# GLA stage: PSUM bank layout, tile placement of the key, state and output products, and their semaphores

A Trainium2 kernel in raw Bass, reviewed for correctness before it was run.

## The reference

~~~python
import math
import jax, jax.numpy as jnp
from jax import lax
import numpy as np
D_MODEL = 1024
BATCH = 1
SEQ = 1024
DEPTH = 2
A_HEADS = 8
A_HEAD_DIM = 64
A_WIDTH = A_HEADS * A_HEAD_DIM
IDX_HEADS = 8
IDX_DIM = 64
TOPK_MAX = 256
Q_BLOCK = 128
REL_BUCKETS = 32
REL_MAX_DIST = 128
B_HEADS = 4
B_KEY_DIM = 64
B_VAL_DIM = 128
B_KEY_WIDTH = B_HEADS * B_KEY_DIM
B_VAL_WIDTH = B_HEADS * B_VAL_DIM
GATE_RANK = 16
GATE_NORMALIZER = 16.0
GLA_CHUNK = 64
LRU_WIDTH = D_MODEL
LRU_BLOCKS = 4
LRU_BLOCK_DIM = LRU_WIDTH // LRU_BLOCKS
CONV_WIDTH = 4
LRU_C = 8.0
EPS = 1e-6
N_EVEN = (DEPTH + 1) // 2
N_ODD = DEPTH // 2
EVEN_SPLIT_SIZES = (
    A_WIDTH, A_WIDTH, A_WIDTH, A_WIDTH,
    IDX_HEADS * IDX_DIM, IDX_DIM, IDX_HEADS,
    B_KEY_WIDTH, B_KEY_WIDTH, B_VAL_WIDTH,
    B_VAL_WIDTH, GATE_RANK,
)
EVEN_IN = sum(EVEN_SPLIT_SIZES)
MIX_WIDTH_EVEN = A_WIDTH + B_VAL_WIDTH
kernel_name = "hybrid_dsa_gla_rglru_sandwich"
def split_points(sizes):
    pts, acc = [], 0
    for sz in sizes[:-1]:
        acc += sz
        pts.append(acc)
    return pts
def rmsnorm(x, w):
    xf = x.astype(jnp.float32)
    y = xf * lax.rsqrt(jnp.mean(xf * xf, axis=-1, keepdims=True) + EPS)
    return (y * w.astype(jnp.float32)).astype(x.dtype)
def t5_bucket(rel):
    n = jnp.maximum(rel, 0)
    max_exact = REL_BUCKETS // 2
    nf = jnp.maximum(n, 1).astype(jnp.float32)
    large = max_exact + (jnp.log(nf / max_exact) / math.log(REL_MAX_DIST / max_exact)
                         * (REL_BUCKETS - max_exact)).astype(jnp.int32)
    large = jnp.minimum(large, REL_BUCKETS - 1)
    return jnp.where(n < max_exact, n, large)
def dsa_attention(q, k, v, q_idx, k_idx, w_idx, rel_table):
    b, s, h, dh = q.shape
    topk = min(TOPK_MAX, s // 4)
    nblk = s // Q_BLOCK
    key_pos = jnp.arange(s)
    def to_blocks(t):
        return jnp.moveaxis(t.reshape(b, nblk, Q_BLOCK, *t.shape[2:]), 1, 0)
    def block_fn(args):
        qb, qib, wb, blk = args
        q_pos = blk * Q_BLOCK + jnp.arange(Q_BLOCK)
        causal = key_pos[None, :] <= q_pos[:, None]
        il = jnp.einsum('bthd,bsd->bths', qib, k_idx).astype(jnp.float32) * IDX_DIM ** -0.5
        score = jnp.einsum('bth,bths->bts', wb.astype(jnp.float32), jax.nn.relu(il))
        score = jnp.where(causal[None], score, -jnp.inf)
        _, idx = lax.top_k(score, topk)
        valid = idx <= q_pos[None, :, None]
        k_sel = jax.vmap(lambda kk, ii: kk[ii])(k, idx)
        v_sel = jax.vmap(lambda vv, ii: vv[ii])(v, idx)
        bias = rel_table[t5_bucket(q_pos[None, :, None] - idx)].astype(jnp.float32)
        logits = jnp.einsum('bthd,btkhd->bthk', qb, k_sel).astype(jnp.float32) * dh ** -0.5
        logits = logits + jnp.moveaxis(bias, -1, -2)
        logits = jnp.where(valid[:, :, None, :], logits, -jnp.inf)
        p = jax.nn.softmax(logits, axis=-1).astype(v.dtype)
        return jnp.einsum('bthk,btkhd->bthd', p, v_sel)
    outs = lax.map(block_fn, (to_blocks(q), to_blocks(q_idx), to_blocks(w_idx),
                              jnp.arange(nblk)))
    return jnp.moveaxis(outs, 0, 1).reshape(b, s, h, dh)
def gla_chunked(q, k, v, log_a):
    b, s, h, dk = q.shape
    dv = v.shape[-1]
    c = GLA_CHUNK
    n = s // c
    f32 = jnp.float32
    def chunk(t):
        return t.astype(f32).reshape(b, n, c, h, t.shape[-1])
    qc = chunk(q) * dk ** -0.5
    kc, vc, gc = chunk(k), chunk(v), chunk(log_a)
    G = jnp.cumsum(gc, axis=2)
    G_last = G[:, :, -1:]
    q_dec = qc * jnp.exp(G)
    k_dec = kc * jnp.exp(-G)
    k_tail = kc * jnp.exp(G_last - G)
    A = jnp.einsum('bnihd,bnjhd->bnhij', q_dec, k_dec)
    mask = jnp.tril(jnp.ones((c, c), dtype=bool))
    A = jnp.where(mask, A, 0.0)
    o_intra = jnp.einsum('bnhij,bnjhv->bnihv', A, vc)
    chunk_state = jnp.einsum('bnjhd,bnjhv->bnhdv', k_tail, vc)
    decay = jnp.exp(G_last[:, :, 0])
    def step(S, inp):
        d, u = inp
        return d[..., None] * S + u, S
    S0 = jnp.zeros((b, h, dk, dv), f32)
    _, S_prev = lax.scan(step, S0, (jnp.moveaxis(decay, 1, 0), jnp.moveaxis(chunk_state, 1, 0)))
    S_prev = jnp.moveaxis(S_prev, 0, 1)
    o_inter = jnp.einsum('bnihd,bnhdv->bnihv', q_dec, S_prev)
    return (o_intra + o_inter).reshape(b, s, h, dv)
def head_rmsnorm(o):
    of = o.astype(jnp.float32)
    return of * lax.rsqrt(jnp.mean(of * of, axis=-1, keepdims=True) + EPS)
def causal_dwconv(x, w, bias):
    s = x.shape[1]
    xp = jnp.pad(x, ((0, 0), (CONV_WIDTH - 1, 0), (0, 0)))
    y = xp[:, 0:s] * w[0]
    for j in range(1, CONV_WIDTH):
        y = y + xp[:, j:j + s] * w[j]
    return y + bias
def rglru(x, w_a, b_a, w_x, b_x, lam):
    b, s, w = x.shape
    xb = x.reshape(b, s, LRU_BLOCKS, LRU_BLOCK_DIM)
    r = jax.nn.sigmoid((jnp.einsum('bsnd,nde->bsne', xb, w_a).reshape(b, s, w) + b_a).astype(jnp.float32))
    i = jax.nn.sigmoid((jnp.einsum('bsnd,nde->bsne', xb, w_x).reshape(b, s, w) + b_x).astype(jnp.float32))
    log_a = -LRU_C * r * jax.nn.softplus(-lam.astype(jnp.float32))
    a = jnp.exp(log_a)
    mult = jnp.sqrt(-jnp.expm1(2.0 * log_a))
    u = mult * (i * x.astype(jnp.float32))
    def combine(e1, e2):
        a1, b1 = e1
        a2, b2 = e2
        return a1 * a2, a2 * b1 + b2
    _, hs = lax.associative_scan(combine, (a, u), axis=1)
    return hs.astype(x.dtype)
def setup_inputs(seed: int = 0) -> dict:
    key = jax.random.key(seed)
    ks = jax.random.split(key, 20)
    f32 = jnp.float32
    def nrm(k, shape, scale):
        return jax.random.normal(k, shape, f32) * scale
    u = jax.random.uniform(ks[16], (N_ODD, LRU_WIDTH), f32, 0.9, 0.999)
    a0 = u ** (1.0 / LRU_C)
    return {
        'x': nrm(ks[0], (BATCH, SEQ, D_MODEL), 1.0),
        'rel_bias': nrm(ks[1], (REL_BUCKETS, A_HEADS), 0.2),
        'pre_norm': 1.0 + nrm(ks[2], (DEPTH, D_MODEL), 0.05),
        'post_norm': 1.0 + nrm(ks[3], (DEPTH, D_MODEL), 0.05),
        'even_w_in': nrm(ks[4], (N_EVEN, D_MODEL, EVEN_IN), D_MODEL ** -0.5),
        'even_gate_w2': nrm(ks[5], (N_EVEN, GATE_RANK, B_KEY_WIDTH), GATE_RANK ** -0.5),
        'even_gate_b2': nrm(ks[6], (N_EVEN, B_KEY_WIDTH), 0.1),
        'even_w_out': nrm(ks[7], (N_EVEN, MIX_WIDTH_EVEN, D_MODEL), MIX_WIDTH_EVEN ** -0.5),
        'odd_w_in': nrm(ks[8], (N_ODD, D_MODEL, 2 * LRU_WIDTH), D_MODEL ** -0.5),
        'odd_conv_w': nrm(ks[9], (N_ODD, CONV_WIDTH, LRU_WIDTH), CONV_WIDTH ** -0.5),
        'odd_conv_b': nrm(ks[10], (N_ODD, LRU_WIDTH), 0.02),
        'odd_w_a': nrm(ks[11], (N_ODD, LRU_BLOCKS, LRU_BLOCK_DIM, LRU_BLOCK_DIM), LRU_BLOCK_DIM ** -0.5),
        'odd_b_a': nrm(ks[12], (N_ODD, LRU_WIDTH), 0.02),
        'odd_w_x': nrm(ks[13], (N_ODD, LRU_BLOCKS, LRU_BLOCK_DIM, LRU_BLOCK_DIM), LRU_BLOCK_DIM ** -0.5),
        'odd_b_x': nrm(ks[14], (N_ODD, LRU_WIDTH), 0.02),
        'odd_lambda': jnp.log(a0) - jnp.log1p(-a0),
        'odd_w_out': nrm(ks[15], (N_ODD, LRU_WIDTH, D_MODEL), LRU_WIDTH ** -0.5),
    }
def reference(x, rel_bias, pre_norm, post_norm, even_w_in, even_gate_w2, even_gate_b2,
              even_w_out, odd_w_in, odd_conv_w, odd_conv_b, odd_w_a, odd_b_a, odd_w_x,
              odd_b_x, odd_lambda, odd_w_out):
    b, s, _ = x.shape
    even_pts = split_points(EVEN_SPLIT_SIZES)
    for layer in range(DEPTH):
        h = rmsnorm(x, pre_norm[layer])
        if layer % 2 == 0:
            e = layer // 2
            proj = h @ even_w_in[e]
            (aq, ak, av, ag, iq, ik, iw, bq, bk, bv, bg, blr) = jnp.split(proj, even_pts, axis=-1)
            a_out = dsa_attention(
                aq.reshape(b, s, A_HEADS, A_HEAD_DIM),
                ak.reshape(b, s, A_HEADS, A_HEAD_DIM),
                av.reshape(b, s, A_HEADS, A_HEAD_DIM),
                iq.reshape(b, s, IDX_HEADS, IDX_DIM), ik,
                iw * IDX_HEADS ** -0.5, rel_bias)
            a_out = a_out.reshape(b, s, A_WIDTH) * jax.nn.silu(ag)
            gate_logit = (blr @ even_gate_w2[e] + even_gate_b2[e]).astype(jnp.float32)
            log_a = jax.nn.log_sigmoid(gate_logit) / GATE_NORMALIZER
            g_out = gla_chunked(
                bq.reshape(b, s, B_HEADS, B_KEY_DIM),
                bk.reshape(b, s, B_HEADS, B_KEY_DIM),
                bv.reshape(b, s, B_HEADS, B_VAL_DIM),
                log_a.reshape(b, s, B_HEADS, B_KEY_DIM))
            g_out = head_rmsnorm(g_out).reshape(b, s, B_VAL_WIDTH).astype(x.dtype) * jax.nn.silu(bg)
            mix = jnp.concatenate([a_out, g_out], axis=-1) @ even_w_out[e]
        else:
            o = layer // 2
            proj = h @ odd_w_in[o]
            xr, g = jnp.split(proj, [LRU_WIDTH], axis=-1)
            xr = causal_dwconv(xr, odd_conv_w[o], odd_conv_b[o])
            hr = rglru(xr, odd_w_a[o], odd_b_a[o], odd_w_x[o], odd_b_x[o], odd_lambda[o])
            mix = (hr * jax.nn.silu(g)) @ odd_w_out[o]
        x = x + rmsnorm(mix, post_norm[layer])
    return x
_drawn_inputs = setup_inputs
def setup_inputs(seed=0):
    import zlib
    import numpy as np
    out = dict(_drawn_inputs(seed))
    spreads = {}
    factors = {'rel_bias': 3.087, 'odd_b_a': 22.387, 'odd_b_x': 8.0}
    for name, (base, spread) in spreads.items():
        noise = np.random.default_rng([zlib.crc32(name.encode()), seed]).standard_normal(out[name].shape)
        drawn = base * np.exp(spread * noise) if base else spread * noise
        out[name] = __import__('jax').numpy.asarray(drawn.astype(out[name].dtype))
    for name, factor in factors.items():
        out[name] = (out[name] * factor).astype(out[name].dtype)
    return out
~~~

## The kernel before

This version passed the check below.

Parts that the change does not touch are left out, as marked.

~~~python
from contextlib import ExitStack, contextmanager
from itertools import zip_longest
import numpy as np
import concourse.bass as bass
from concourse import mybir
F32 = mybir.dt.float32
F32R = mybir.dt.float32r
BF16 = mybir.dt.bfloat16
I32 = mybir.dt.int32
ALU = mybir.AluOpType
ACT = mybir.ActivationFunctionType
P = 128
T = 1024
D = 1024
NT = T // P
KD = D // P
HALF = 512
A_HEADS, A_DIM = 8, 64
PAIRS = A_HEADS // 2
TOPK = 256
B_HEADS, B_KEY, B_VAL = 4, 64, 128
CHUNK = 64
NCH = T // CHUNK
RANK = 16
BUCKETS, MAX_DIST = 32, 128
NEAR = 2 * P
LRU_BLOCKS = 4
EPS = 1e-6
LRU_C = 8.0
NEG = -3.0e38
AQ, AK, AV, AG = 0, 512, 1024, 1536
IQ, IK, BQ, BV, BG, BLR = 2048, 2560, 2632, 3144, 3656, 4168
IW_BLR_AT = 96
QBS = list(range(TOPK // P, NT))
GROUPS = ([2, 5, 7], [3, 4, 6])
COL = {qb: n for n, qb in enumerate(GROUPS[0] + GROUPS[1])}
BITS = 31
LOGIT_SCALE = (A_DIM ** -0.5, 1.0)
def pieces(w):
    return (1, w) if w <= HALF else (2, w // 2)
class Tally:
    def __init__(self, sem):
        self.sem, self.n = sem, 0
    def __call__(self, ins, by=1):
        ins.then_inc(self.sem, by)
        self.n = self.n + by
        return ins
# ... lines 48 to 56 left out
def build(nc, x, rel_bias, pre_norm, post_norm, even_w_in, even_gate_w2, gate_b2, even_w_out,
          odd_w_in, odd_channels, odd_w_a, odd_w_x, odd_w_out, near_buckets, out):
    ctx = ExitStack()
    KB = 1024
    BASE = 16512
# ... lines 62 to 65 left out
    def dram(name, shape):
        return nc.dram_tensor(name, shape, F32).ap()
    def sem(name):
        return ctx.enter_context(nc.semaphore(name))
# ... lines 70 to 115 left out
    SM = R1 + 62 * KB + 256
# ... lines 117 to 192 left out
    ps = ctx.enter_context(nc.psum_tensor("ps", [P, 8, HALF], F32))
# ... lines 194 to 201 left out
    C_AV, C_BV, C_BQK, C_AG, C_BG, C_PAIR, C_WOE, C_ODD, C_WOO = 4, 8, 12, 16, 20, 24, 32, 40, 56
    BQK_ORDER = (0, 2, 1, 3)
    def dst_slot(c):
        return c % 4 if c < C_BQK else c % 2
    N_IQ = C_AV + 1
    FIRST = [(c, hf) for hf in range(2) for c in range(N_IQ)]
    PRODUCTS = [("first", q) for q in range(2 * N_IQ)] + [("iw",)]
# ... lines 209 to 213 left out
    BY_DVE = ("first", "iw", "pair")
# ... lines 215 to 231 left out
    def before_in_slot(c):
        return c - 4 if c < C_BQK else (c - 4 if c < C_BQK + 2 else c - 2)
    def gla_at(t):
        turned = 7 * t // 4 + 1
        return turned, turned + 1, min(turned + 3, 15)
    INDEXED = []
# ... lines 238 to 271 left out
    row_in, units_begun = sem("row_in"), sem("units_begun")
    ms_hi, ms_lo, mix_full, post_rms, post_done, x1_ready = (sem(n) for n in ("ms_hi", "ms_lo", "mix_full", "post_rms", "post_done", "x1_ready"))
    x1_in, x1_out = [sem("x1_in0"), sem("x1_in1")], [sem("x1_out0"), sem("x1_out1")]
    rms1_ready, h1_ready, h1_turned, h1h_done, h1l_done = (sem(n) for n in ("rms1_ready", "h1_ready", "h1_turned", "h1h_done", "h1l_done"))
    par_in, lam_1, lam_3 = sem("par_in"), sem("lam_1"), sem("lam_3")
    gw_in, gw_hi, gw_lo, gw_used = sem("gw_in"), sem("gw_hi"), sem("gw_lo"), sem("gw_used")
    xr_ready, conv_done, xch_done, xcl_done = sem("xr_ready"), sem("conv_done"), sem("xch_done"), sem("xcl_done")
    odd_full, xr_pad, sgg_done, silu_g_done = sem("odd_full"), sem("xr_pad"), sem("sgg_done"), sem("silu_g_done")
    input_gated, recurred = sem("input_gated"), sem("recurred")
    gate_full, gate_sig, decay_done, tanh_done, ratio_done, mult_done, y_done = (
        sem(n) for n in ("gate_full", "gate_sig", "decay_done", "tanh_done", "ratio_done", "mult_done", "y_done"))
    x2_in, o2_out = [sem("x2_in0"), sem("x2_in1")], [sem("o2_out0"), sem("o2_out1")]
    ys_hi, ys_lo, mix2_full, post2_rms, post2_done, x2_ready = (sem(n) for n in ("ys_hi", "ys_lo", "mix2_full", "post2_rms", "post2_done", "x2_ready"))
    dve_step, act_step, pool_step, pe_step = sem("dve_step"), sem("act_step"), sem("pool_step"), sem("pe_step")
    ODD_SEQ = [(0, 0), (0, 1), (1, 0), (1, 1), (0, 2), (0, 3), (2, 0), (2, 1),
               (1, 2), (1, 3), (3, 0), (3, 1), (2, 2), (2, 3), (3, 2), (3, 3)]
    ODD_HALVES = [(0, 0), (1, 0), (0, 1), (1, 1)] + [(i, hf) for i in range(2, len(ODD_SEQ)) for hf in range(2)]
    ODD_BANK = [0, 1, 6, 7]
    W2_BANK = [2, 4, 0, 6]
    def odd_half(n, m, hf):
        return ODD_HALVES.index((ODD_SEQ.index((n, m)), hf))
    def evictions(i):
        conv = sum(ODD_SEQ[c][1] < 2 for c, hf in ODD_HALVES[:i + 1])
        return conv, i + 1 - conv
    S_BANK = [2, 4]
    IX_BANK = [2, 4, 6]
    TURN_BANK = [1, 6]
    def PAIR_BANK(p, f):
        return 7 if (p, f) == (0, 1) else 0
    def keys(qb):
        return max(NEAR, (qb + 1) * P)
    NW = PAIRS * NT
    BLOCKS, blocks_of = [], []
    for n in range(NW):
        qb = n % NT
        blocks_of.append([])
        for first in range(0, qb + 1, 4):
            blocks_of[-1].append(len(BLOCKS))
            BLOCKS.append((n, first, min(4, qb + 1 - first)))
    def buffer_of(n, e):
        return 2 * e + n % 2
    def column_of(n, e):
        return n % 2 * 2 + e
    B_PIECES = [(j, hf) for hf in range(2) for j in range(KD // 2)]
    def pieces_at(a):
        return (2 * (a - 28), 2 * (a - 28) + 1) if 28 <= a < 28 + len(B_PIECES) // 2 else (None, None)
    parts = [(p, f, part) for p in range(PAIRS) for f in range(4) for part in range(4)][8:]
    FILLERS, ended = [], {}
    for a, count in enumerate([4, 4, 2, 2, 2, 2, 4, 4] + [2] * 16):
# ... lines 321 to 328 left out
    def _(sp):
# ... lines 330 to 372 left out
        def store_gla(t):
            sp.wait_ge(o_out, t + 1)
            sp.dma_start(gla_d[t * P:(t + 1) * P, :], g_st[:, t % 2, :]).then_inc(gla_out[t % 2], 16)
        for c in range(C_AG, C_PAIR):
            for hf in range(2):
# ... lines 378 to 384 left out
        def load_near(p):
            for e in range(2):
                if p >= 2:
                    sp.wait_ge(near_ready, 2 * ((p - 2) * NT + NT - 1) + e + 1)
                sp.dma_start(near[:, p % 2 * 2 + e, :], bass.AP(tensor=bias_d.tensor, offset=(2 * p + e) * P * 3 * P + P - 1,
                                                                ap=[[3 * P - 1, P], [1, NEAR]])).then_inc(near_in[p % 2 * 2 + e], 16)
        sp.wait_ge(bias_out, 16)
        sp.wait_ge(proj_full, nth_product("pair", 0, 0) + 1)
# ... lines 393 to 403 left out
        load_raw(C_PAIR + 3)
        sp.wait_ge(o_out, NT)
        for hf in range(2):
            sp.wait_ge(gate_out[hf], 16 * KD)
# ... lines 408 to 485 left out
    def _(pool):
        def low(c):
# ... lines 488 to 497 left out
            else:
                s = dst_slot(c)
                pool.tensor_tensor(wL[:, s, :, :], raw[:, c % 2, :, :], wH[:, s, :, :].bitcast(F32), ALU.subtract).then_inc(w_lo, 1)
        pool.memset(ident[:, :], 0.0).then_inc(pool_step, 1)
        pool.memset(epst, EPS).then_inc(const_done, 1)
        pool.memset(onet, 1.0).then_inc(const_done, 1)
# ... lines 504 to 527 left out
        pool.wait_ge(mask_low, 2)
        pool.tensor_copy(nearm[:, 0, P:NEAR], mask_of(0)).then_inc(near_base, 1)
        pool.tensor_copy(nearm[:, 1, :], mask_of(1)).then_inc(near_base, 1)
        for c in range(8, C_BQK + 2):
# ... lines 532 to 535 left out
        pool.wait_ge(pool_step, 4)
        pool.memset(reset[:, 0:T:CHUNK], 0.0).then_inc(gla_const, 1)
        pool.affine_select(out=tri_f[:, :], in_=tri_f[:, :], compare_op=ALU.is_gt, fill=1.0, base=0,
                           pattern=[[-1, P]], channel_multiplier=1).then_inc(pool_step, 1)
        pool.wait_ge(pool_step, 5)
        pool.memset(tri_f[0:64, 64:P], 0.0).then_inc(pool_step, 1)
        pool.wait_ge(pool_step, 6)
        pool.tensor_copy(tri[:, :], tri_f[:, :]).then_inc(gla_const, 1)
        for c in range(C_BQK + 2, C_AG + 2):
            low(c)
        pool.wait_ge(decs_ready, 2)
        pool.memset(att[:, :, :, :], 0.0).then_inc(gla_const, 1)
        pool.memset(state[:, 0, :, :], 0.0).then_inc(gla_const, 1)
        for i in range(KD):
            for hf in range(2):
# ... lines 551 to 559 left out
        def near_bias(n, e):
# ... lines 561 to 567 left out
            dst = mask_of(qb)[:, (qb + 1) * P - w:]
            pool.tensor_tensor(dst, nearm[:, qb, NEAR - w:NEAR], near[:, p % 2 * 2 + e, NEAR - w:NEAR], ALU.add).then_inc(near_ready, 1)
        def near_first(n):
            if n in QBS:
# ... lines 572 to 612 left out
    def _(act):
        def high(c):
            act.wait_ge(raw_in[c % 2], 16 * (c // 2 + 1))
            if C_WOE <= c < C_ODD or c >= C_WOO:
                k = c - (C_WOE if c < C_ODD else C_WOO)
                if c < C_ODD:
                    act.wait_ge(proj_full, len(PRODUCTS))
                    act.activation(woH[:, k, :], raw_row[:, c % 2, :], ACT.Copy).then_inc(w_hi, 1)
                else:
                    act.wait_ge(gate_full, 4 * LRU_BLOCKS)
                    if k >= 2:
                        act.wait_ge(odd_full, len(ODD_HALVES) - (2 if k == 2 else 0))
                    act.activation(w2oH[k][:, :], raw_row[:, c % 2, :], ACT.Copy).then_inc(w_hi, 1)
                return
            if c >= C_ODD:
# ... lines 628 to 630 left out
                if i >= 3:
                    act.wait_ge(odd_full, ODD_HALVES.index((i - 3, 1)) + 1)
                act.activation(w_slot_H[i % 3][:, :, :], raw[:, c % 2, :, :], ACT.Copy).then_inc(w_hi, 1)
                return
            if c >= C_AV:
                act.wait_ge(proj_full, last_product(before_in_slot(c)) + 1)
            act.activation(wH[:, dst_slot(c), :, :], raw[:, c % 2, :, :], ACT.Copy).then_inc(w_hi, 1)
        steps = Tally(act_step)
        def own(ins):
            steps(ins)
            act.wait_ge(act_step, steps.n)
# ... lines 642 to 653 left out
        def high_h(t):
            act.wait_ge(h_turned, t + 1)
            b = S_BANK[t % 2]
            act.activation(hH[:, :, t * P:(t + 1) * P], ps[:, b:b + 2, :].rearrange("p b (k n) -> p (b k) n", n=P),
                           ACT.Copy).then_inc(hh_done, 1)
        def high_mixed():
            act.wait_ge(mixed_in, 32)
            act.wait_ge(mixed_pad, 2)
            act.activation(mxH[:, :, :], rawm[:, :, :], ACT.Copy).then_inc(mixed_hi, 1)
        def high_first(q):
            c, hf = FIRST[q]
            cols = slice(hf * HALF, (hf + 1) * HALF)
            act.wait_ge(proj_full, q + 1)
            if c < C_AV:
                act.wait_ge(h_ready, c + 1)
                act.activation(iqH[:, c, cols], ps[:, q % 2, :], ACT.Copy).then_inc(proj_high, 1)
            else:
                act.activation(iwblr[0:A_HEADS, cols], ps[64:64 + A_HEADS, q % 2, :], ACT.Copy)
                act.activation(iwblr[IW_BLR_AT:IW_BLR_AT + RANK, cols], ps[IW_BLR_AT:IW_BLR_AT + RANK, q % 2, :], ACT.Copy)
                act.activation(ikH[0:64, cols], ps[0:64, q % 2, :], ACT.Copy).then_inc(proj_high, 1)
        norm0(0)
        norm0(1)
# ... lines 676 to 697 left out
        for q in range(3, 2 * N_IQ):
            high_first(q)
            if q == 3:
                act.wait_ge(bias_sum, 1)
                act.activation(brow[:, :], ps[0:A_HEADS, 7, 0:3 * P], ACT.Copy).then_inc(bias_row, 1)
                act.wait_ge(bias_row, 1)
                act.dma_start(bias_d, brow[:, :].unsqueeze(1).to_broadcast([A_HEADS, P, 3 * P])).then_inc(bias_out, 16)
            if q == 6:
                high(4)
# ... lines 707 to 718 left out
        def values_out(name, s, t):
            q = nth_product(name, s, t)
            act.wait_ge(proj_full, q + 1)
            dst = v if name == "av" else bv
            act.activation(dst[:, t, s * NEAR:(s + 1) * NEAR], ps[:, q % 2, 0:NEAR], ACT.Copy).then_inc(proj_copied, 1)
        act.wait_ge(bias_out, 16)
        for i, (name, a, b) in enumerate(INDEXED):
# ... lines 726 to 741 left out
        for t in range(NT):
            values_out("bv", 1, t)
        for pr, g_l, g_n in ((0, g_a, g_b), (1, kdec[:, 1, :], g_b1)):
            for hf in range(2):
                q = nth_product("gate", pr, hf)
                act.wait_ge(proj_full, q + 1)
                act.activation(g_l[:, hf * HALF:(hf + 1) * HALF], ps[:, q % 2, :], ACT.Identity, bias=b2[:, pr:pr + 1]).then_inc(proj_copied, 1)
            act.wait_ge(proj_copied, copy_count("gate", pr, 1))
            own(act.activation(g_n[:, :], g_l[:, :], ACT.Abs))
            own(act.activation(g_n[:, :], g_n[:, :], ACT.Exp, scale=-1.0))
            act.activation(g_n[:, :], g_n[:, :], ACT.Ln, bias=onet).then_inc(ln_ready, 1)
        def exponents(pr):
            if pr:
                act.wait_ge(decs_ready, 1)
            act.wait_ge(cum_ready, 2 * pr + 1)
            act.activation(g_a[:, :], g_c[:, :], ACT.Exp, scale=1.0 / 16).then_inc(exp_ready, 1)
            act.activation(g_b[:, :], g_c[:, :], ACT.Exp, scale=-1.0 / 16).then_inc(exp_ready, 1)
            act.wait_ge(cum_ready, 2 * pr + 2)
            act.activation(g_d[:, :], g_d[:, :], ACT.Exp, scale=-1.0 / 16).then_inc(exp_ready, 1)
        for n, i in enumerate(BQK_ORDER):
            for hf in range(2):
                q = nth_product("bqk", i, hf)
                act.wait_ge(proj_full, q + 1)
                act.activation(bqk[:, i, hf * HALF:(hf + 1) * HALF], ps[:, q % 2, :], ACT.Copy).then_inc(proj_copied, 1)
            high(C_BQK + 2 + n)
            if n % 2:
                exponents(n // 2)
        def keys_out(t):
            act.wait_ge(kn_full, t + 1)
            if t >= 2:
                act.wait_ge(u_full, 2 * (t - 1))
            act.activation(kn[:, t % 2, :, :], ps[:, 2, 0:2 * P].rearrange("p (a n) -> p a n", a=2), ACT.Copy).then_inc(kn_ready, 1)
        def gla_result(u):
            act.wait_ge(o_full, u + 1)
            b = 4 + u % 2
            if u:
                act.wait_ge(o_out, u)
            if u >= 2:
                act.wait_ge(gla_out[u % 2], 16 * (u // 2))
            act.activation(g_st[:, u % 2, :], ps[:, b, :], ACT.Copy)
            for h in range(B_HEADS):
                ins = act.activation(gjunk[:, h, :], ps[:, b, h * B_VAL:(h + 1) * B_VAL], ACT.Square,
                                     accum_out=gssq[:, u * B_HEADS + h:u * B_HEADS + h + 1])
            ins.then_inc(o_out, 1)
        for i in range(16):
            c, hf = C_AG + i // 2, i % 2
            q = nth_product("g", c, hf)
            act.wait_ge(proj_full, q + 1)
            if c > C_AG:
                act.wait_ge(gate_out[hf], 16 * (c - C_AG))
            act.activation(gst[:, hf, :], ps[:, q % 2, :], ACT.Copy)
            if i:
                act.wait_ge(silu_done, i)
            act.activation(g_sig[:, :], ps[:, q % 2, :], ACT.Sigmoid).then_inc(proj_copied, 1)
            if hf:
                high(c + 2)
            for t in range(NT):
                if i == gla_at(t)[0]:
                    keys_out(t)
            for t in range(NT):
                if i == gla_at(t)[2]:
                    gla_result(t)
        act.wait_ge(o_out, NT)
        act.activation(grms, gssq, ACT.Sqrt, bias=epst, scale=1.0 / B_VAL).then_inc(gla_root, 1)
        def split_pair(p, f):
            hf, j = divmod(f, 2)
            act.wait_ge(proj_full, nth_product("pair", p, f) + 1)
            if p >= 2:
                for e in range(2):
                    act.wait_ge(s_full[e], NT * (p - 1))
            act.activation(qkH[p % 2][:, j, hf * HALF:(hf + 1) * HALF], ps[:, PAIR_BANK(p, f), :], ACT.Copy,
                           scale=LOGIT_SCALE[j]).then_inc(proj_high, 1)
        def exponent(n, e):
# ... lines 815 to 818 left out
        def copy_turned(g, e):
# ... lines 820 to 824 left out
            else:
                act.wait_ge(pv_done, 2 * g)
            act.activation(pT[:, e, 0:m * P], ps[:, TURN_BANK[e], 0:m * P], ACT.Copy).then_inc(turn_out, 1)
        for f in range(2):
            split_pair(0, f)
# ... lines 830 to 854 left out
        def split_mix(t):
            if t >= 2:
                act.wait_ge(mix_full, t - 1)
            act.activation(msH[:, t % 2, :, :], mixT[:, :, t * P:(t + 1) * P], ACT.Copy).then_inc(ms_hi, 1)
        split_mix(0)
        split_mix(1)
# ... lines 861 to 863 left out
        for t in range(NT + 1):
# ... lines 865 to 874 left out
            if t:
                u = t - 1
                act.wait_ge(h1_turned, u + 1)
                act.activation(h1H[:, :, u * P:(u + 1) * P], ps[:, 6:8, :].rearrange("p b (k n) -> p (b k) n", n=P),
                               ACT.Copy).then_inc(h1h_done, 1)
        act.wait_ge(xr_pad, 1)
        def xr_of(n, j, hf):
            i = odd_half(n, j, hf)
            act.wait_ge(odd_full, i + 1)
            if n and hf == 0:
                act.wait_ge(conv_done, 2 * (n - 1) + j + 1)
            act.activation(xr[:, j, 3 + hf * HALF:3 + (hf + 1) * HALF], ps[:, ODD_BANK[i % 4], :], ACT.Copy).then_inc(xr_ready, 1)
        def xch_of(n, j):
            if n:
                act.wait_ge(gate_full, 4 * n)
            act.wait_ge(conv_done, 2 * n + j + 1)
            act.activation(xcH[:, j, :], xc[:, j, :], ACT.Copy).then_inc(xch_done, 1)
        def gate_weights(n):
            act.wait_ge(gw_in, 32 * n + 32)
            if n:
                act.wait_ge(gate_full, 4 * n)
            act.activation(gwH[:, :, :, :], gw_raw[:, :, :, :], ACT.Copy).then_inc(gw_hi, 1)
        def silu_of(n, j):
            if n:
# ... lines 899 to 912 left out
        def decays(n):
            act.wait_ge(gate_sig, 4 * n + 4)
            for j in range(2):
                J = 2 * n + j
# ... lines 917 to 922 left out
        def split_y(k):
# ... lines 924 to 927 left out
            act.wait_ge(y_done, k + 1)
            act.activation(ysH[k][:, :], y[:, k, :], ACT.Copy).then_inc(ys_hi, 1)
        act.wait_ge(lam_3, 1)
        high(C_ODD + 2)
# ... lines 932 to 983 left out
    def _(dve):
        steps = Tally(dve_step)
        def own(ins):
            steps(ins)
            dve.wait_ge(dve_step, steps.n)
# ... lines 989 to 995 left out
        def low_h(t):
# ... lines 997 to 999 left out
            dve.tensor_tensor(hL[:, :, toks], ps[:, b:b + 2, :].rearrange("p b (k n) -> p (b k) n", n=P),
                              hH[:, :, toks].bitcast(F32), ALU.subtract).then_inc(hl_done, 1)
        def low_first(q):
            c, hf = FIRST[q]
# ... lines 1004 to 1026 left out
        for qb in QBS:
            w = (qb + 1) * P
            for h in range(A_HEADS):
# ... lines 1030 to 1032 left out
                else:
                    dve.wait_ge(acc_done, n)
                    dve.scalar_tensor_tensor(score_of(qb), relu[:, n % 2, 0:w], wq[:, qb, h:h + 1], score_of(qb),
                                             ALU.mult, ALU.add).then_inc(acc_done, 1)
                n += 1
        dve.wait_ge(diag_done, len(QBS))
        cand_f = cand[:, :].bitcast(F32)
        def count(qb, threshold, op, dst):
            j = COL[qb]
            return steps(dve.tensor_scalar(junk1[:, j % 3, 0:(qb + 1) * P], score_of(qb), threshold, None, op, ALU.add,
                                           accum_out=dst[:, j:j + 1]))
        def settle(i):
            cols = slice(0, 6)
            dve.wait_ge(dve_step, steps.n)
            own(dve.tensor_scalar(rej[:, cols], cnt[:, cols], float(TOPK), float(1 << (BITS - 1 - i)), ALU.is_lt, ALU.mult))
            if i < BITS - 1:
                own(dve.scalar_tensor_tensor(cand[:, cols], cand[:, cols], 1 << (BITS - 2 - i), rej[:, cols],
                                             ALU.bitwise_xor, ALU.bitwise_xor))
            else:
                own(dve.tensor_tensor(cand[:, cols], cand[:, cols], rej[:, cols], ALU.bitwise_xor))
        def gates_summed(pr):
            dve.wait_ge(ln_ready, pr + 1)
            g_l, g_n = ((g_a, g_b), (kdec[:, 1, :], g_b1))[pr]
            own(dve.scalar_tensor_tensor(g_l[:, :], g_l[:, :], 0.0, g_n[:, :], ALU.min, ALU.subtract))
            dve.tensor_tensor_scan(g_c[:, :], reset[:, :], g_l[:, :], 0.0, ALU.mult, ALU.add).then_inc(cum_ready, 1)
            dve.wait_ge(cum_ready, 2 * pr + 1)
            gc = g_c[:, :].rearrange("p (c n) -> p c n", n=CHUNK)
            last = gc[:, :, CHUNK - 1:CHUNK].to_broadcast([P, NCH, CHUNK])
            dve.tensor_tensor(g_d[:, :].rearrange("p (c n) -> p c n", n=CHUNK), gc, last, ALU.subtract).then_inc(cum_ready, 1)
        def keys_decayed(pr):
            dve.wait_ge(exp_ready, 3 * pr + 1)
            dve.wait_ge(proj_copied, copy_count("bqk", 2 + pr, 1))
            dve.tensor_copy(decay[:, pr, :], g_a[:, CHUNK - 1:T:CHUNK])
            dve.scalar_tensor_tensor(bqk[:, pr, :], bqk[:, pr, :], B_KEY ** -0.5, g_a[:, :], ALU.mult, ALU.mult)
            dve.wait_ge(exp_ready, 3 * pr + 2)
            dve.tensor_tensor(kdec[:, pr, :], bqk[:, 2 + pr, :], g_b[:, :], ALU.mult)
            dve.wait_ge(exp_ready, 3 * pr + 3)
            dve.tensor_tensor(bqk[:, 2 + pr, :], bqk[:, 2 + pr, :], g_d[:, :], ALU.mult).then_inc(decs_ready, 1)
        def gla_step(t):
            dve.wait_ge(gla_const, 4)
            dve.wait_ge(att_full, t + 1)
            if t >= 2:
                dve.wait_ge(o_full, t - 1)
            dve.copy_predicated(att[:, t % 2, :, :], tri[:, :].unsqueeze(1).to_broadcast([P, B_HEADS, P]),
                                ps[:, 3, :].rearrange("p (h n) -> p h n", h=B_HEADS)).then_inc(att_ready, 1)
            for c in (2 * t, 2 * t + 1):
                if c == NCH - 1:
                    break
                dve.wait_ge(u_full, c + 1)
                if c:
                    dve.wait_ge(st_ready, c)
                if c >= 3:
                    dve.wait_ge(o_full, (c - 3) // 2 + 1)
                for pr in range(2):
                    for e in range(2):
                        rows = slice(64 * e, 64 * e + 64)
                        ins = dve.scalar_tensor_tensor(state[rows, (c + 1) % 4, pr, :], state[rows, c % 4, pr, :],
                                                       decay[rows, pr, c:c + 1],
                                                       ps[rows, 6 + c % 2, pr * 2 * B_VAL + e * B_VAL:pr * 2 * B_VAL + (e + 1) * B_VAL],
                                                       ALU.mult, ALU.add)
                ins.then_inc(st_ready, 1)
        def beside(n):
            if n == 24:
                dve.wait_ge(gla_const, 1)
                gates_summed(0)
            if n == 28:
                keys_decayed(0)
                gates_summed(1)
            if n == 32:
                keys_decayed(1)
            for t in range(NT):
                if n == 34 + 3 * t:
                    gla_step(t)
        for g in range(2):
            for qb in GROUPS[g]:
                count(qb, 0.0, ALU.is_ge, cnt)
            dve.wait_ge(dve_step, steps.n)
        own(dve.tensor_scalar(rej[:, :], cnt[:, :], float(TOPK), -1.0, ALU.is_lt, ALU.mult))
        own(dve.tensor_scalar(cand[:, :], rej[:, :], 1 << 30, None, ALU.bitwise_xor))
        for g in range(2):
            for qb in GROUPS[g]:
                count(qb, cand_f[:, COL[qb]:COL[qb] + 1], ALU.is_ge, cnt)
            dve.wait_ge(dve_step, steps.n)
        for i in range(BITS - 1):
# ... lines 1117 to 1131 left out
        def make_mask(qb):
# ... lines 1133 to 1137 left out
            own(dve.scalar_tensor_tensor(rank[:, 0:w], score_of(qb), th, rank[:, 0:w], ALU.is_gt, ALU.add))
            dve.tensor_scalar(mask_of(qb), rank[:, 0:w], -1.0, -NEG, ALU.add, ALU.mult).then_inc(mask_ready, 1)
            dve.wait_ge(mask_ready, QBS.index(qb) + 1)
        def odd_decay():
# ... lines 1142 to 1177 left out
        def inverses(n):
# ... lines 1179 to 1181 left out
            own(dve.reciprocal(inv, lsum[:, c:c + 2]))
            dve.tensor_copy(rl[:, n % 2, :, :], inv.unsqueeze(2).to_broadcast([P, 2, A_DIM])).then_inc(rl_ready, 1)
        def attended(n):
            p, qb = divmod(n, NT)
# ... lines 1186 to 1191 left out
            else:
                own(dve.tensor_copy(rl_wide[:, :], ps[:, 7, P:2 * P]))
            dve.tensor_tensor(mixT[:, p, toks], ps[:, 7, 0:P], rl_wide[:, :], ALU.mult).then_inc(out_done, 1)
        def gate_first_pair():
            dve.wait_ge(a_gate_0_in, 16)
# ... lines 1197 to 1236 left out
        def after(t, b, weight, full_rms, xt, tmp, x_in_sems, posts, xs, wait_out=None):
# ... lines 1238 to 1245 left out
            dst = xt if wait_out is None else tmp
            dve.tensor_tensor(dst[:, t % 2, :], xt[:, t % 2, :], tmp[:, t % 2, :], ALU.add).then_inc(xs, 1)
        for t in range(NT + 1):
            if t < NT:
# ... lines 1250 to 1256 left out
            if t:
# ... lines 1258 to 1260 left out
                for i in range(2):
                    ins = dve.tensor_tensor(h1L[i][:, :, toks], ps[:, 6 + i, :].rearrange("p (k n) -> p k n", n=P),
                                            h1H[:, 4 * i:4 * i + 4, toks].bitcast(F32), ALU.subtract)
                ins.then_inc(h1l_done, 1)
            if t == 4:
                odd_decay()
        dve.wait_ge(mix_full, NT)
        dve.memset(xr[:, :, 0:3], 0.0).then_inc(xr_pad, 1)
        def convolve(n, j):
            J = 2 * n + j
# ... lines 1271 to 1275 left out
            for i in range(1, 4):
# ... lines 1277 to 1279 left out
                else:
                    ins.then_inc(conv_done, 1)
        def low_conv(n, j):
            dve.wait_ge(xch_done, 2 * n + j + 1)
# ... lines 1284 to 1287 left out
        def ratio(n, j):
            dve.wait_ge(tanh_done, 2 * n + j + 1)
            own(dve.tensor_tensor(t_r[:, j, :], t_a[:, j, :], t_a[:, j, :], ALU.mult))
            dve.scalar_tensor_tensor(y[:, 2 * n + j, :], t_r[:, j, :], 1.0, y[:, 2 * n + j, :], ALU.add, ALU.mult).then_inc(ratio_done, 1)
        def silu_half(n, j, hf):
            i = odd_half(n, 2 + j, hf)
# ... lines 1294 to 1296 left out
        def recur(n, j):
            dve.wait_ge(mult_done, 2 * n + j + 1)
            dve.wait_ge(input_gated, 2 * n + j + 1)
            own(dve.tensor_tensor(t_i[:, j, :], t_i[:, j, :], t_r[:, j, :], ALU.mult))
            dve.tensor_tensor_scan(y[:, 2 * n + j, :], t_a[:, j, :], t_i[:, j, :], 0.0, ALU.mult, ALU.add).then_inc(recurred, 1)
            dve.wait_ge(recurred, 2 * n + j + 1)
        def gated(n, j):
# ... lines 1304 to 1354 left out
    def _(pe):
        steps = Tally(pe_step)
        def own(ins):
            steps(ins)
            pe.wait_ge(pe_step, steps.n)
# ... lines 1360 to 1390 left out
        pe.wait_ge(w2_in, 48)
        pe.matmul(ps[0:A_HEADS, 7, 0:3 * P], reltab[:, :], nbt[:, :], start=True, stop=True).then_inc(bias_sum, 1)
        pe.wait_ge(const_done, 3)
        def turn_h(t, src, first_bank, full):
# ... lines 1395 to 1442 left out
        def head_scores(qb, c):
# ... lines 1444 to 1449 left out
            for ins in both:
                ins.then_inc(sc_full, 1)
        for name, a, b in INDEXED:
            if name == "score":
                head_scores(a, b)
            else:
                token_tile(name, a, b)
        for name, i in (("av", 1), ("bv", 0), ("bv", 1)):
            if name == "bv" and i == 0:
                pe.wait_ge(acc_done, len(QBS) * A_HEADS)
            for t in range(NT):
                token_tile(name, i, t)
        rank_rows = slice(IW_BLR_AT, IW_BLR_AT + RANK)
        pe.wait_ge(w2_in, 64)
        for pr in range(2):
            for hf in range(2):
                q = nth_product("gate", pr, hf)
                bank_free(q)
                pe.matmul(ps[:, q % 2, :], w2[rank_rows, pr, :], iwblr[rank_rows, hf * HALF:(hf + 1) * HALF],
                          start=True, stop=True).then_inc(proj_full, 1)
        for n, i in enumerate(BQK_ORDER):
            for hf in range(2):
                column_half(C_BQK + n, nth_product("bqk", i, hf), hf)
        def gla_turn(t):
            toks = slice(t * P, (t + 1) * P)
            if t == 0:
                pe.wait_ge(decs_ready, 2)
                pe.wait_ge(gla_const, 4)
                pe.wait_ge(relu_done, len(QBS) * A_HEADS)
            else:
                pe.wait_ge(kn_ready, t)
            for pr in range(2):
                last = pe.transpose(ps[:, 2, pr * P:(pr + 1) * P], bqk[:, 2 + pr, toks], ident[:, :])
            last.then_inc(kn_full, 1)
            if t:
                pe.wait_ge(att_ready, t)
            for h in (0, 2, 1, 3):
                rows = slice(h % 2 * 64, h % 2 * 64 + 64)
                last = pe.matmul(ps[:, 3, h * P:(h + 1) * P], kdec[rows, h // 2, toks], bqk[rows, h // 2, toks],
                                 start=True, stop=True)
                if h == 2:
                    own(last)
            last.then_inc(att_full, 1)
        def gla_update(t):
            pe.wait_ge(kn_ready, t + 1)
            for cc in range(2):
                c = 2 * t + cc
                if c >= 2:
                    pe.wait_ge(st_ready, c - 1)
                rows = slice(cc * CHUNK, (cc + 1) * CHUNK)
                for pr in range(2):
                    last = pe.matmul(ps[:, 6 + cc, pr * NEAR:(pr + 1) * NEAR], kn[rows, t % 2, pr, :],
                                     bv[rows, t, pr * NEAR:(pr + 1) * NEAR], start=True, stop=True)
                last.then_inc(u_full, 1)
        def gla_output(u):
            pe.wait_ge(att_ready, u + 1)
            pe.wait_ge(st_ready, 2 * u + 1)
            if u >= 2:
                pe.wait_ge(o_out, u - 1)
            for h in (0, 2, 1, 3):
                cols = slice(h * B_VAL, (h + 1) * B_VAL)
                rows = slice(h % 2 * 64, h % 2 * 64 + 64)
                for cc in range(2):
                    c = 2 * u + cc
                    out_rows = slice(cc * CHUNK, (cc + 1) * CHUNK)
                    pe.matmul(ps[out_rows, 4 + u % 2, cols],
                              bqk[rows, h // 2, c * CHUNK:(c + 1) * CHUNK], state[rows, c % 4, h // 2, :],
                              start=True, stop=False)
                last = pe.matmul(ps[:, 4 + u % 2, cols], att[:, u % 2, h, :], bv[:, u, cols], start=False, stop=True)
                if h == 2:
                    own(last)
            last.then_inc(o_full, 1)
        for i in range(16):
            c, hf = C_AG + i // 2, i % 2
            column_half(c, nth_product("g", c, hf), hf)
            for stage, work in enumerate((gla_turn, gla_update, gla_output)):
                for t in range(NT):
                    if i == gla_at(t)[stage]:
                        work(t)
        def pair_part(p, f, part):
            hf, j = divmod(f, 2)
            if part == 0:
                pe.wait_ge(w_lo, C_PAIR + 2 * p + j + 1)
                if (p, f) == (0, 0):
                    pe.wait_ge(proj_copied, copy_count("g", C_PAIR - 1, 1))
                elif (p, f) == (0, 1):
                    pe.wait_ge(st_ready, NCH - 2)
                else:
                    pe.wait_ge(proj_free, low_count("pair", p, f) - 1)
            last = weights_first(PAIR_BANK(p, f), (wH[:, j], wL[:, j]), hf, ks=range(2 * part, 2 * part + 2))
            if part == 3:
                last.then_inc(proj_full, 1)
        def head_logits(n):
            p, qb = divmod(n, NT)
            toks = slice(qb * P, (qb + 1) * P)
            h, l = qkH[p % 2], qkL[p % 2]
            pe.wait_ge(proj_free, low_count("pair", p, 1 if qb < NT // 2 else 3))
            if n:
                for e in range(2):
                    pe.wait_ge(s_masked[e], n)
            both = side_by_side([head_product(e, S_BANK[e], keys(qb), (h[:, 0, toks], l[:, 0, toks]), (h[:, 1, :], l[:, 1, :]))
                                 for e in range(2)])
            for e, ins in enumerate(both):
                ins.then_inc(s_full[e], 1)
        def turn(g):
            n, first, m = BLOCKS[g]
# ... lines 1556 to 1564 left out
        def spread_inverse(n):
            pe.wait_ge(rl_ready, n + 1)
            if n:
                pe.wait_ge(out_done, n)
            pe.transpose(ps[:, 7, P:2 * P], rl[:, n % 2, :, :], ident[:, :]).then_inc(rl_full, 1)
        def weigh(g):
            n, first, m = BLOCKS[g]
# ... lines 1572 to 1577 left out
            for ins in both:
                ins.then_inc(pv_done, 1)
        def turn_gla(i):
            j, hf = B_PIECES[i]
# ... lines 1582 to 1589 left out
        for f in range(2):
            for part in range(4):
                pair_part(0, f, part)
        pe.wait_ge(o_out, NT)
        for a in range(NW + 2):
            parts = filler(a)
# ... lines 1596 to 1708 left out
_WHOLE = ["x", "rel_bias", "pre_norm", "post_norm", "even_w_in", "even_gate_w2", "even_w_out", "odd_w_in",
# ... lines 1710 to 1733 left out
def kernel(**inputs):
# ... lines 1735 to 1739 left out
    for name, a in arrays.items():
        feeds[f"in_{name}"] = a
        args[name] = nc.dram_tensor(f"in_{name}", a.shape, mybir.dt.from_np(a.dtype), kind="ExternalInput").ap()
    args["out"] = nc.dram_tensor("out_0", (1, T, D), F32, kind="ExternalOutput").ap()
# ... lines 1744 to 1747 left out
~~~

## The change

The change lets the two heads of a pair run side by side on the tensor engine. Even and odd heads take different 64-row tiles and write different PSUM banks, so the mid-stage drains through `own(last)` go away. The chunk-state product computes only each head's own 64x128 block, so one full-partition vector instruction updates the state of a pair. The transposed keys move into the unused upper half of the first output bank, and the waits are rewritten for the sharing.

~~~diff
--- before.py
+++ after.py
@@ -292,8 +292,9 @@
         return ODD_HALVES.index((ODD_SEQ.index((n, m)), hf))
     def evictions(i):
         conv = sum(ODD_SEQ[c][1] < 2 for c, hf in ODD_HALVES[:i + 1])
         return conv, i + 1 - conv
+    ATT_BANK, O_BANK = 2, 4
     S_BANK = [2, 4]
     IX_BANK = [2, 4, 6]
     TURN_BANK = [1, 6]
     def PAIR_BANK(p, f):
@@ -768,20 +769,20 @@
                 exponents(n // 2)
         def keys_out(t):
             act.wait_ge(kn_full, t + 1)
             if t >= 2:
-                act.wait_ge(u_full, 2 * (t - 1))
-            act.activation(kn[:, t % 2, :, :], ps[:, 2, 0:2 * P].rearrange("p (a n) -> p a n", a=2), ACT.Copy).then_inc(kn_ready, 1)
+                act.wait_ge(u_full, 4 * (t - 1))
+            act.activation(kn[:, t % 2, :, :], ps[:, O_BANK, NEAR:2 * NEAR].rearrange("p (a n) -> p a n", a=2), ACT.Copy).then_inc(kn_ready, 1)
         def gla_result(u):
             act.wait_ge(o_full, u + 1)
-            b = 4 + u % 2
             if u:
                 act.wait_ge(o_out, u)
             if u >= 2:
                 act.wait_ge(gla_out[u % 2], 16 * (u // 2))
-            act.activation(g_st[:, u % 2, :], ps[:, b, :], ACT.Copy)
+            act.activation(g_st[:, u % 2, :].rearrange("p (j e n) -> p e j n", j=2, e=2),
+                           ps[:, O_BANK:O_BANK + 2, 0:NEAR].rearrange("p e (j n) -> p e j n", j=2), ACT.Copy)
             for h in range(B_HEADS):
-                ins = act.activation(gjunk[:, h, :], ps[:, b, h * B_VAL:(h + 1) * B_VAL], ACT.Square,
+                ins = act.activation(gjunk[:, h, :], ps[:, O_BANK + h % 2, h // 2 * B_VAL:(h // 2 + 1) * B_VAL], ACT.Square,
                                      accum_out=gssq[:, u * B_HEADS + h:u * B_HEADS + h + 1])
             ins.then_inc(o_out, 1)
         for i in range(16):
             c, hf = C_AG + i // 2, i % 2
@@ -1069,28 +1070,25 @@
             dve.wait_ge(exp_ready, 3 * pr + 3)
             dve.tensor_tensor(bqk[:, 2 + pr, :], bqk[:, 2 + pr, :], g_d[:, :], ALU.mult).then_inc(decs_ready, 1)
         def gla_step(t):
             dve.wait_ge(gla_const, 4)
-            dve.wait_ge(att_full, t + 1)
+            dve.wait_ge(att_full, 2 * (t + 1))
             if t >= 2:
                 dve.wait_ge(o_full, t - 1)
-            dve.copy_predicated(att[:, t % 2, :, :], tri[:, :].unsqueeze(1).to_broadcast([P, B_HEADS, P]),
-                                ps[:, 3, :].rearrange("p (h n) -> p h n", h=B_HEADS)).then_inc(att_ready, 1)
+            dve.copy_predicated(att[:, t % 2, :, :].rearrange("p (j e) n -> p e j n", j=2),
+                                tri[:, :].unsqueeze(1).unsqueeze(1).to_broadcast([P, 2, 2, P]),
+                                ps[:, ATT_BANK:ATT_BANK + 2, 0:NEAR].rearrange("p e (j n) -> p e j n", j=2)).then_inc(att_ready, 1)
             for c in (2 * t, 2 * t + 1):
                 if c == NCH - 1:
                     break
-                dve.wait_ge(u_full, c + 1)
+                dve.wait_ge(u_full, 4 * (t + 1))
                 if c:
                     dve.wait_ge(st_ready, c)
                 if c >= 3:
                     dve.wait_ge(o_full, (c - 3) // 2 + 1)
                 for pr in range(2):
-                    for e in range(2):
-                        rows = slice(64 * e, 64 * e + 64)
-                        ins = dve.scalar_tensor_tensor(state[rows, (c + 1) % 4, pr, :], state[rows, c % 4, pr, :],
-                                                       decay[rows, pr, c:c + 1],
-                                                       ps[rows, 6 + c % 2, pr * 2 * B_VAL + e * B_VAL:pr * 2 * B_VAL + (e + 1) * B_VAL],
-                                                       ALU.mult, ALU.add)
+                    ins = dve.scalar_tensor_tensor(state[:, (c + 1) % 4, pr, :], state[:, c % 4, pr, :], decay[:, pr, c:c + 1],
+                                                   ps[:, 6 + c % 2, pr * B_VAL:(pr + 1) * B_VAL], ALU.mult, ALU.add)
                 ins.then_inc(st_ready, 1)
         def beside(n):
             if n == 24:
                 dve.wait_ge(gla_const, 1)
@@ -1477,48 +1475,50 @@
                 pe.wait_ge(gla_const, 4)
                 pe.wait_ge(relu_done, len(QBS) * A_HEADS)
             else:
                 pe.wait_ge(kn_ready, t)
+            outputs = sum(gla_at(u)[2] < gla_at(t)[0] for u in range(NT))
+            if outputs:
+                pe.wait_ge(o_out, outputs)
             for pr in range(2):
-                last = pe.transpose(ps[:, 2, pr * P:(pr + 1) * P], bqk[:, 2 + pr, toks], ident[:, :])
+                last = pe.transpose(ps[:, O_BANK, NEAR + pr * P:NEAR + (pr + 1) * P], bqk[:, 2 + pr, toks], ident[:, :])
             last.then_inc(kn_full, 1)
             if t:
                 pe.wait_ge(att_ready, t)
-            for h in (0, 2, 1, 3):
-                rows = slice(h % 2 * 64, h % 2 * 64 + 64)
-                last = pe.matmul(ps[:, 3, h * P:(h + 1) * P], kdec[rows, h // 2, toks], bqk[rows, h // 2, toks],
-                                 start=True, stop=True)
-                if h == 2:
-                    own(last)
-            last.then_inc(att_full, 1)
+            for pr in range(2):
+                both = [pe.matmul(ps[:, ATT_BANK + e, pr * P:(pr + 1) * P], kdec[64 * e:64 * e + 64, pr, toks],
+                                  bqk[64 * e:64 * e + 64, pr, toks], start=True, stop=True) for e in range(2)]
+            for ins in both:
+                ins.then_inc(att_full, 1)
         def gla_update(t):
             pe.wait_ge(kn_ready, t + 1)
-            for cc in range(2):
-                c = 2 * t + cc
-                if c >= 2:
-                    pe.wait_ge(st_ready, c - 1)
-                rows = slice(cc * CHUNK, (cc + 1) * CHUNK)
-                for pr in range(2):
-                    last = pe.matmul(ps[:, 6 + cc, pr * NEAR:(pr + 1) * NEAR], kn[rows, t % 2, pr, :],
-                                     bv[rows, t, pr * NEAR:(pr + 1) * NEAR], start=True, stop=True)
-                last.then_inc(u_full, 1)
+            if t:
+                pe.wait_ge(st_ready, 2 * t)
+            for pr in range(2):
+                four = [pe.matmul(ps[64 * e:64 * e + 64, 6 + cc, pr * P:(pr + 1) * P],
+                                  kn[64 * cc:64 * cc + 64, t % 2, pr, 64 * e:64 * e + 64],
+                                  bv[64 * cc:64 * cc + 64, t, (2 * pr + e) * B_VAL:(2 * pr + e + 1) * B_VAL],
+                                  start=True, stop=True) for cc in range(2) for e in range(2)]
+            for ins in four:
+                ins.then_inc(u_full, 1)
         def gla_output(u):
             pe.wait_ge(att_ready, u + 1)
             pe.wait_ge(st_ready, 2 * u + 1)
-            if u >= 2:
-                pe.wait_ge(o_out, u - 1)
-            for h in (0, 2, 1, 3):
-                cols = slice(h * B_VAL, (h + 1) * B_VAL)
-                rows = slice(h % 2 * 64, h % 2 * 64 + 64)
+            pe.wait_ge(kn_ready, sum(gla_at(t)[0] <= gla_at(u)[2] for t in range(NT)))
+            if u:
+                pe.wait_ge(o_out, u)
+            for pr in range(2):
+                cols = slice(pr * B_VAL, (pr + 1) * B_VAL)
                 for cc in range(2):
                     c = 2 * u + cc
-                    out_rows = slice(cc * CHUNK, (cc + 1) * CHUNK)
-                    pe.matmul(ps[out_rows, 4 + u % 2, cols],
-                              bqk[rows, h // 2, c * CHUNK:(c + 1) * CHUNK], state[rows, c % 4, h // 2, :],
-                              start=True, stop=False)
-                last = pe.matmul(ps[:, 4 + u % 2, cols], att[:, u % 2, h, :], bv[:, u, cols], start=False, stop=True)
-                if h == 2:
-                    own(last)
+                    for e in range(2):
+                        pe.matmul(ps[cc * CHUNK:(cc + 1) * CHUNK, O_BANK + e, cols],
+                                  bqk[64 * e:64 * e + 64, pr, c * CHUNK:(c + 1) * CHUNK],
+                                  state[64 * e:64 * e + 64, c % 4, pr, :], start=True, stop=False)
+                for e in range(2):
+                    h = 2 * pr + e
+                    last = pe.matmul(ps[:, O_BANK + e, cols], att[:, u % 2, h, :], bv[:, u, h * B_VAL:(h + 1) * B_VAL],
+                                     start=False, stop=True)
             last.then_inc(o_full, 1)
         for i in range(16):
             c, hf = C_AG + i // 2, i % 2
             column_half(c, nth_product("g", c, hf), hf)
~~~

## The check

The check is the build for the chip, then a run in the instruction-level simulator with its race detector on. The run must end, and the outputs must be finite and agree with the reference within bounds. The ways it can end:

A. it passes
B. a data race: two accesses to the same memory (SBUF, PSUM or DRAM) that nothing orders, a PSUM bank conflict among them
C. a semaphore race: a wait that different increments can meet, or an increment or clear that is not ordered with a wait and can change what the wait sees
D. deadlock or hang: instructions wait on each other for ever, whether the build finds the cycle, the simulator stops, or the run times out
E. NaN or inf turns up in an output or on the way
F. wrong values: finite, but they differ from the reference by more than the check allows
G. a read of memory that was never written or still holds another tile's data, or an access out of bounds
H. the build refuses the kernel: no space, an operand or instruction that the hardware rules do not allow, or a check of the builder such as low-precision accumulation
I. the chip stops the program with an error

## The review, before the run

Schedule from `gla_at`: turns at i = 1, 2, 4, 6, 8, 9, 11, 13. Updates come one later. Outputs are at 4, 5, 7, 9, 11, 12, 14, 15. Within one i, PE issues the column half, then turn, update and output.

**Bank 4, the riskiest place.** It holds output columns 0:256 and transposed keys 256:512. PE writes both and ACT reads both, so ordering must hold for the whole bank.
- A turn waits `kn_ready >= t`, so the previous keys are read. It also waits `o_out >= outputs`, counting outputs at a strictly smaller i. Strict is right because a turn precedes an output of the same i. The counts are 0, 0, 0, 2, 3, 3, 4, 6.
- An output waits for every turn issued so far, including one at the same i: 3, 3, 4, 6, 7, 7, 8, 8. It also waits `o_out >= u`, which covers the old `u % 2` alternation now gone.
- ACT therefore never reads bank 4 or 5 under a PE write.

**Deadlock.** At i = 4, PE output 0 needs `kn_ready` 3. ACT reaches `keys_out(2)` before `gla_result(0)`, and needs only turn 2 and `u_full >= 4`, from update 0 at i = 2.
- At i = 9, output 3 needs `kn_ready` 6. `keys_out(5)` needs `u_full >= 16`, from update 3 at i = 7.
- Turn 7 needs `o_out` 6, from ACT's i = 12.
- - `high(c + 2)` runs earlier in ACT's trip and, of PE, needs only the column half PE has already issued.
- DVE publishes `att_ready` before waiting for `u_full`, so turn 1 gets past its wait before update 0.
- `gla_step(3)` at c = 7 needs `o_full` 3 (i = 7). At c = 11 it needs 5 (i = 11), and update 6 needs that result at i = 12. No cycle.

**Counts.** `att_full` rises by 2 per turn and is awaited at `2 * (t + 1)`. `u_full` rises by 4 per update and is awaited at `4 * (t + 1)` and `4 * (t - 1)`. The increments sit on the pr = 1 products, whose tile positions repeat those of pr = 0, so they cover both pairs. The next turn or update waits on DVE's reply, so later increments cannot meet an earlier threshold. `st_ready >= 2 * t` equals the stronger of the two old waits.

**Row tiles.** The PSUM page of the Trainium skill forbids different row tiles writing one bank at once.
- Scores: e = 0 in bank 2, e = 1 in bank 3.
- Updates: cc = 0 in bank 6, cc = 1 in bank 7.
- Outputs: e = 0 in bank 4, e = 1 in bank 5, plus full-row products.
- No bank sees both 64-row tiles within the stage, so dropping `own` is sound. Later attention use of banks 2 to 5 follows `o_out >= NT`.

**Written bits.** In an output, cc = 0 and cc = 1 start in separate quadrants and the full product then accumulates. The pr = 1 start clears bits only after pr = 0 has finished. Transposes never fall inside an open group.

**Layouts.** Head h = 2·pr + e.
- The `(j e)` and `(j e n)` rearranges, the squares at bank `h % 2`, column `h // 2`, and `bv` at `(2 * pr + e) * B_VAL` all agree.
- Update rows 64e hold that head's channels. The full-partition state update reads exactly the 128x128 block written, so nothing is unwritten.
- The mask broadcast and the two permuted copies use three free dimensions.

**Buffers.** `kn` reuse is covered by `u_full`. `att` and the four state slots are covered by `o_full`, as before. Bank 7 passes to the pair products after `st_ready >= NCH - 2`.

**Remaining doubt.** Least trust goes to the builder's acceptance of the three-free-dimension `copy_predicated`. Next is the column-tiled update, if `kn` or `bv` were float32r (declarations not shown). The old output products already wrote partitions 64:128, which makes refusal unlikely. The arithmetic keeps its products and order.

A 86%, B 4%, C 1%, D 2%, E 0.5%, F 2%, G 0.5%, H 3.5%, I 0.5%.

Forecast: A

## The result

The version passed the check. It also gave the right result on a Trainium2 chip.

## Which parts matter

Each of these was run through the same check:

- the change without its part at lines 772 to 783 (from `act.wait_ge(u_full, 2 * (t - 1))`) of the kernel before: failed with a data race ("PsumBankConflict: PSUM bank conflict (core 0): Activation READ(ps) and the earlier PE WRITE(ps) both use PSUM bank 2, partitions 0-31, and nothing orders them: the earlier instruction is PE instruction #1570 and engine Activation is only synchronized with PE instructions through #1567. Two engines may not access one 2048-byte PSUM bank within the same 32-partition quadrant at the same time, reads included and whether or not their bytes overlap (here partitions 0-127 on PE and 0-127 on Activation): the bank is one single-ported RAM per partition and the h")
- the change without its part at lines 1073 to 1077 (from `dve.wait_ge(att_full, t + 1)`) of the kernel before: failed with a data race ("PsumBankConflict: PSUM bank conflict (core 0): DVE READ(ps) and the earlier PE WRITE(ps) both use PSUM bank 3, partitions 0-31, and nothing orders them: the earlier instruction is PE instruction #1571 and engine DVE is only synchronized with PE instructions through #1570. Two engines may not access one 2048-byte PSUM bank within the same 32-partition quadrant at the same time, reads included and whether or not their bytes overlap (here partitions 0-127 on PE and 0-127 on DVE): the bank is one single-ported RAM per partition and the hardware does not arbi")
- the change without its part at lines 1486 to 1520 (from `for h in (0, 2, 1, 3):`) of the kernel before: deadlocked ("DeadlockException: Deadlock detected! / simulate(): machine quiescent with 52 timeline(s) still parked — deadlock: /   core 0 I-1398: parked on SemWait { wait: SyncWait { sync_type: semaphore, id: 123, ant_name: Some("proj_full"), wait_mode: sem_ge_imm, wait_value: Some(59), wait_reg: None }, receive_overhead_ns: 4 }")

## Why

**Scores in banks 2 and 3, keys out of bank 2.** The scores now go to `ps[:, ATT_BANK + e, ...]` and the transposed keys to the upper half of `O_BANK`. The keys' signal, `last.then_inc(kn_full, 1)`, sits on the second transpose and says nothing about the four score products behind it. That raises no conflict in bank 2 because ACT now reads `ps[:, O_BANK, NEAR:2 * NEAR]`.

The run without the ACT part decides this. It fails with a conflict on bank 2, with ACT synchronized through PE #1567 and the write at #1570. The numbers fit one turn: transposes up to #1567, then the scores of pair 0 in banks 2 and 3, then pair 1 in bank 2 (#1570) and bank 3 (#1571).

**Count of `att_full`.** Both products of the last pair increment it, so a turn adds 2, and DVE waits for `2 * (t + 1)`. The run without the DVE part waits for `t + 1` and fails on bank 3: write #1571, synchronized through #1570. In trip t = 0 a wait for 1 is met by the e = 0 product, one instruction before the e = 1 product in bank 3. A one-instruction gap fits only that trip, because from t = 1 on a wait for `t + 1` is already met by earlier turns, which DVE's `u_full` waits have covered by then. That run also restored the old source layout of `copy_predicated`, so it does not isolate the threshold from the layout.

**Producer and consumer must move together.** With the PE products restored, a turn adds only 1 to `att_full`. In PE's order turn 0 (i = 1) comes before turn 1 (i = 2), and turn 1 waits for `att_ready` 1 ahead of its own scores. DVE's `gla_step(0)` waits for `att_full` 2 before it increments `att_ready`. Its second increment would come from turn 1, so each waits for the other. The tool shows only one parked wait, on `proj_full` for 59. PE stopping inside i = 2 would leave such a wait unmet, but the report does not name the cycle.

**Bank 4 shared by outputs and keys.** Three new or raised waits, with the turn's unchanged `pe.wait_ge(kn_ready, t)`, keep ACT's reads apart from PE's writes:
- A turn waits `o_out` for outputs with `gla_at(u)[2] < gla_at(t)[0]`: 0, 0, 0, 2, 3, 3, 4, 6.
- An output waits `kn_ready` for turns with `<=`: 3, 3, 4, 6, 7, 7, 8, 8.
- An output waits `pe.wait_ge(o_out, u)`, since outputs no longer alternate between banks 4 and 5.

Small slips here would break it (all not run):
- `<=` in the turn would make turn 2 at i = 4 wait for output 0, which PE issues later in that same trip: a deadlock.
- `<` in the output would let output 0 write bank 4 while ACT may still read turn 2's keys.
- The old `u - 1` would let output 1 write while ACT reads output 0. `kn_ready` 3 does not cover that, because ACT runs `keys_out(2)` before `gla_result(0)` at i = 4.

**State update.** The four tiled products fill all 128 partitions of each pair's 128 columns in banks 6 and 7. The single `scalar_tensor_tensor` reads exactly that block. `u_full` gains 4 per update and is awaited at `4 * (t + 1)`. Update t + 1 waits `st_ready` for `2 * (t + 1)`, so later increments cannot meet an earlier threshold.

**Removal of `own(last)`.** The two 64-row tiles write different banks in every product: 2/3, 6/7 and 4/5. The pass fits this.

The evidence does not settle whether each of the three new or raised bank 4 waits is needed on its own, since no run removed them singly.

## On a chip

This version also gave the right result on a Trainium2 chip, so the run itself is not open. The simulator's conflict report stands for a real hazard: by the Trainium skill's PSUM page, two engines, or two TensorE row tiles, in one bank and quadrant at once raise a collision error or give wrong data. Nothing shown repeats the chip run under other timing, and no speed figure is given.

## The review in hindsight

The forecast was right. The deciding step was listing the trips of `gla_at` and working out both sets of bank 4 waits as numbers, then using PE's order inside a trip to explain the strict comparison: "Strict is right because a turn precedes an output of the same i."

The count paragraph also holds. `att_full` and `u_full` were matched to their new thresholds, and the runs with the DVE part and the PE part left out fail in ways that fit that account for `att_full`.

The doubt left for the end, whether the builder would accept `copy_predicated` with three free dimensions and the column-tiled update, was closed by the pass.

One thin spot: the review hardly discussed why ACT's key read had to leave bank 2. The run with the ACT part left out shows that `kn_full` does not cover the score products now written there.

## What to carry to other kernels

When a change moves data between PSUM banks, list for each bank every writer and reader after the move, and check that each wait covers the whole bank: a signal on one product does not cover a later write to that bank. When the number of increments per trip changes, change every threshold on that semaphore with it; one run above raced where a threshold was too low, and another deadlocked with the new thresholds over the old increments. Where two stages share a bank on a schedule, write out the awaited counts trip by trip and check them against the program order inside a trip.
